# A change to a kernel

A Trainium2 kernel in raw Bass for eight cores. Each change is traced through the code before it is run; then its result is given, and at the end why.

## The inputs

From the reference program:

~~~python
D_MODEL = 1024
BATCH = 16
SEQ = 2048
DEPTH = 2
DEC_BATCH = 8
DEC_SEQ = 32
PAST_LEN = 2048
CHUNK = 64
W_ATTN = D_MODEL // 4
W_CONV = D_MODEL // 4
W_GMLP = D_MODEL // 4
W_POOL = D_MODEL // 4
MIX_WIDTH = W_ATTN + W_CONV + W_GMLP + W_POOL
HEAD_DIM = 64
N_Q_HEADS = W_ATTN // HEAD_DIM
N_KV_HEADS = 2
Q_PER_KV = N_Q_HEADS // N_KV_HEADS
KV_WIDTH = N_KV_HEADS * HEAD_DIM
WINDOW = 128
WINDOW_CHUNKS = WINDOW // CHUNK
ROPE_THETA = 500000.0
ROT_DIM = HEAD_DIM // 4
CONV_WIDTH = 3
GMLP_CHUNK = 128
GMLP_GROUPS = 4
GMLP_GROUP_DIM = W_GMLP // GMLP_GROUPS
POOL_WINDOWS = (2, 4, 8, 16)
POOL_GROUP_DIM = W_POOL // len(POOL_WINDOWS)
POOL_HIST = max(POOL_WINDOWS) - 1
D_FF = 2816
FFN_CONV_WIDTH = 3
NORM_EPS = 1e-6
PROJ_WIDTH = W_ATTN + 2 * KV_WIDTH + 3 * W_CONV + 2 * W_GMLP + W_POOL
kernel_name = 'hybrid_streaming_encoder_step'
def setup_inputs(seed: int = 0) -> dict:
    key = jax.random.key(seed)
    ks = jax.random.split(key, 24)
    f32 = jnp.float32
    def nrm(k, shape, s):
        return jax.random.normal(k, shape, f32) * s
    return {
        'x_prompt': nrm(ks[0], (BATCH, SEQ, D_MODEL), 1.0),
        'x_sample': nrm(ks[1], (DEC_BATCH, DEC_SEQ, D_MODEL), 1.0),
        'cache_attn_k': nrm(ks[2], (DEC_BATCH, DEPTH, WINDOW, N_KV_HEADS, HEAD_DIM), 1.0),
        'cache_attn_v': nrm(ks[3], (DEC_BATCH, DEPTH, WINDOW, N_KV_HEADS, HEAD_DIM), 1.0),
        'state_conv': nrm(ks[4], (DEC_BATCH, DEPTH, CONV_WIDTH - 1, W_CONV), 1.0),
        'state_pool': nrm(ks[5], (DEC_BATCH, DEPTH, POOL_HIST, W_POOL), 1.0),
        'state_ffn_conv': nrm(ks[6], (DEC_BATCH, DEPTH, FFN_CONV_WIDTH - 1, 2 * D_FF), 1.0),
        'g_mix': 1.0 + nrm(ks[7], (DEPTH, D_MODEL), 0.01),
        'w_in': nrm(ks[8], (DEPTH, D_MODEL, PROJ_WIDTH), D_MODEL ** -0.5),
        'attn_sink': nrm(ks[9], (DEPTH, N_Q_HEADS), 0.5),
        'conv_w': nrm(ks[10], (DEPTH, CONV_WIDTH, W_CONV), CONV_WIDTH ** -0.5),
        'gmlp_ln_g': 1.0 + nrm(ks[11], (DEPTH, W_GMLP), 0.01),
        'gmlp_ln_b': nrm(ks[12], (DEPTH, W_GMLP), 0.01),
        'gmlp_w': nrm(ks[13], (DEPTH, GMLP_GROUPS, GMLP_CHUNK, GMLP_CHUNK), GMLP_CHUNK ** -0.5),
        'gmlp_b': nrm(ks[14], (DEPTH, GMLP_GROUPS, GMLP_CHUNK), 0.01),
        'pool_w': nrm(ks[15], (DEPTH, len(POOL_WINDOWS), POOL_GROUP_DIM, POOL_GROUP_DIM), POOL_GROUP_DIM ** -0.5),
        'pool_scale': 1.0 + nrm(ks[16], (DEPTH, W_POOL), 0.01),
        'w_out': nrm(ks[17], (DEPTH, MIX_WIDTH, D_MODEL), MIX_WIDTH ** -0.5),
        'g_ffn': 1.0 + nrm(ks[18], (DEPTH, D_MODEL), 0.01),
        'w_up': nrm(ks[19], (DEPTH, D_MODEL, 2 * D_FF), D_MODEL ** -0.5),
        'ffn_conv_w': nrm(ks[20], (DEPTH, FFN_CONV_WIDTH, 2 * D_FF), FFN_CONV_WIDTH ** -0.5),
        'w_down': nrm(ks[21], (DEPTH, D_FF, D_MODEL), D_FF ** -0.5),
        'g_final': 1.0 + nrm(ks[22], (D_MODEL,), 0.01),
    }
~~~

## The kernel

This version passes the check below. Parts that the changes do not touch are left out, as marked.

~~~python
import numpy as np
from contextlib import ExitStack
import concourse.bass as bass
import concourse.mybir as mybir
from concourse.bass_utils import run_bass_kernel_spmd
F32 = mybir.dt.float32
BF16 = mybir.dt.bfloat16
AF = mybir.ActivationFunctionType
AX = mybir.AxisListType
ALU = mybir.AluOpType
NCORES = 8
D = 1024
# ... lines 13 to 22 left out
NUT = NJ
NDT = 16
NFT = NUT + NDT
NST = 16
# ... lines 27 to 38 left out
def _rope_tables(pos):
# ... lines 40 to 45 left out
    ct = np.ones((128, T), np.float32)
# ... lines 47 to 125 left out
    def inc(self, *key):
        self.n += self.step
        assert key not in self.val, key
        self.val[key] = self.n
        return self.sem, self.step
    def at(self, *key):
        return self.sem, 1 if self.known is None else self.known[key]
class Ring:
    def __init__(self, bufs):
        self.bufs, self.keys, self.place = bufs, [], {}
    def add(self, *key):
        self.place[key] = len(self.keys)
        self.keys.append(key)
    def buf(self, *key):
        return self.bufs[self.place[key] % len(self.bufs)]
    def slot(self, *key):
        return self.place[key] % len(self.bufs)
    def before(self, *key):
        n = self.place[key] - len(self.bufs)
        return self.keys[n] if n >= 0 else None
class Part:
    def __init__(self, i, x, m):
        u, l = CHAIN[i]
        self.i, self.x, self.u, self.l, self.sm, self.id = i, x, u, l, x == 1, (i, x)
# ... lines 150 to 159 left out
        self.xT = m["xT"][3 if sm else u % 3]
# ... lines 161 to 177 left out
        return [1] if self.first and qb == 0 else [0, 1]
    def col(self, base, i=0):
        return self.l * C_LAYER + base + i
def final_x(i):
# ... lines 182 to 194 stand in the diff
        parts = self.c.parts
        self.setup()
        for s in range(NST + 2):
            mp = parts[s] if s < NST else []
            fp = parts[s - 1] if 1 <= s <= NST else []
            op = parts[s - 2] if s >= 2 and CHAIN[s - 2][1] == 1 else []
            self.start(s, mp, fp)
            if s == 0:
                self.opening(mp)
                continue
# ... lines 205 to 212 stand in the diff
        for q in [q[0] for q in self.c.parts if q[0].u == p.u + 3 and q[0].l == 0]:
            self.x_load(q, c)
    def start(self, s, mp, fp):
        if mp:
            self.tables(mp[0])
    def opening(self, mp):
        main, samp = mp
        for k in range(4):
            self.norm_sq(main, "M", k)
            self.norm_sum(main, "M", k)
        self.norm_rs(main, "M")
# ... lines 224 to 226 left out
        for k in range(8):
            self.norm_hn(main, "M", k)
        self.proj_q(main, 0)
        self.proj_q(main, 1)
        self.proj_k(main)
        for k in range(4):
            self.norm_sq(samp, "M", k)
            self.norm_sum(samp, "M", k)
        self.norm_rs(samp, "M")
        self.conv(main, 0)
        for k in range(8):
            self.norm_hn(samp, "M", k)
        self.scores(main, 0)
        self.exps(main, 0)
        self.proj_q(samp, 0)
        self.proj_q(samp, 1)
        self.proj_k(samp)
# ... lines 244 to 252 left out
        self.proj_u(main, 0)
        self.proj_u(main, 1)
        self.gelu_u(main)
        for tb in range(4):
            self.value(main, tb)
        self.pool_in(main, 0)
        self.pool_in(main, 1)
        self.scores(main, 2)
        self.attend(main, 0)
        self.value_rs(main)
# ... lines 263 to 265 left out
        self.value_ln(main, 0)
        self.value_ln(main, 1)
# ... lines 268 to 273 left out
        self.value_ln(main, 2)
        self.value_ln(main, 3)
        self.pool_mean(main, 0)
# ... lines 277 to 280 left out
        self.pool_out(main, 0)
        self.pool_mean(main, 1)
        self.proj_u(samp, 0)
        self.proj_u(samp, 1)
        self.gelu_u(samp)
        self.attend(main, 3)
        self.back(main, 2)
        self.pool_out(main, 1)
        self.gate(main, 0)
        self.gate(main, 1)
        self.back(main, 3)
        self.gate(main, 2)
        self.gate(main, 3)
# ... lines 294 to 297 left out
        self.pool_in(samp, 0)
        self.pool_in(samp, 1)
# ... lines 300 to 302 left out
        self.value(samp, 0)
# ... lines 304 to 308 left out
        self.pool_mean(samp, 0)
        self.pool_mean(samp, 1)
        self.out(main, 3)
        self.norm_sq(main, "F", 1)
        self.norm_sum(main, "F", 0)
        self.value_rs(samp)
        self.value_ln(samp, 0)
        self.attend(samp, 0)
        self.pool_out(samp, 0)
        self.pool_out(samp, 1)
# ... lines 319 to 322 left out
        self.norm_sum(main, "F", 1)
        self.gate(samp, 0)
# ... lines 325 to 327 left out
        self.norm_sum(main, "F", 2)
        for c in range(4):
            self.out(samp, c)
        self.norm_sum(main, "F", 3)
# ... lines 332 to 337 left out
        for k in range(4):
            self.norm_sq(samp, "F", k)
            self.norm_sum(samp, "F", k)
# ... lines 341 to 346 left out
    def conv(self, p, hf):
        self.conv_h(p, hf)
        self.conv_c(p, hf)
        self.conv_b(p, hf)
    def f_next(self, s, t):
        n = (s - 1) * NFT + t
        for k in (n + 7, n + 3):
            if (k < WIDE) == (k == n + 7):
                self.f_load(1 + k // NFT, k % NFT)
    def slot_up(self, s, j, mp, fp, op):
# ... lines 357 to 362 stand in the diff
            self.f_next(s, j)
            self.up(fp[0], j)
            if s > 1 or j >= 4:
                self.f_store(s, j)
        if j == 1:
# ... lines 368 to 370 left out
        if op and 2 <= j < 10:
            self.fin_y(op[0], j - 2)
        if op and 3 <= j < 11:
            self.fin_store(op[0], j - 3)
        if len(op) > 1 and j == 3:
# ... lines 376 to 381 stand in the diff
        if s == 2 and j == 5:
            self.state_mix(mp[1])
# ... lines 384 to 389 stand in the diff
                self.norm_sq(p, "M", j - 4)
        if j == 9:
            self.norm_rs(main, "M")
        if 10 <= j < 14:
            self.norm_hn(main, "M", 2 * (j - 10))
            self.norm_hn(main, "M", 2 * (j - 10) + 1)
        if j == 13 and both:
            self.norm_rs(mp[1], "M")
            for k in range(8):
                self.norm_hn(mp[1], "M", k)
        for p in mp:
            if j == 14:
                self.proj_q(p, 0)
        for p in mp:
            if j == 14:
                self.proj_q(p, 1)
            if j == 15:
                self.proj_k(p)
        if both:
            if j in (17, 19):
                for p in mp:
                    self.conv_h(p, (j - 17) // 2)
                    self.conv_c(p, (j - 17) // 2)
                    self.conv_b(p, (j - 17) // 2)
        else:
            if j in (16, 18):
                self.conv_h(main, (j - 16) // 2)
                self.conv_c(main, (j - 16) // 2)
            if j in (17, 19):
                self.conv_b(main, (j - 17) // 2)
# ... lines 420 to 422 left out
        for p in mp:
            if j in (20, 21):
                self.proj_u(p, j - 20)
# ... lines 426 to 437 left out
    def slot_down(self, s, d, mp, fp):
        if mp and d == 14:
            self.norm_sum(mp[0], "F", 3)
            for k in range(4 * len(mp) - 4):
                self.norm_sum(mp[1], "F", k)
# ... lines 443 to 463 left out
                self.down(p, d)
                if p.last and d == 4:
                    self.state_save("f", p)
            self.f_store(s, NUT + d)
# ... lines 468 to 473 stand in the diff
        if s == 3 and d == 4:
            for k in range(8):
                self.x_load(self.c.parts[4][0], k)
        if d == 0:
            if both:
                self.state_save("k", mp[1])
            for p in mp:
                self.gelu_u(p)
            for tb in range(4):
                self.value(main, tb)
        if d == 2:
            self.value_rs(main)
# ... lines 486 to 490 left out
        if d == 1:
            self.pool_in(main, 0)
# ... lines 493 to 496 left out
        if d == 2:
            self.pool_in(main, 1)
# ... lines 499 to 502 left out
        if d == 2:
            self.value_ln(main, 0)
            self.value_ln(main, 1)
        if d == 3:
            self.value_ln(main, 2)
            self.value_ln(main, 3)
        if d == 4:
            self.pool_mean(main, 0)
        if d == 5:
            self.gate(main, 0)
            self.gate(main, 1)
            if both:
                self.pool_in(mp[1], 0)
                self.scores(mp[1], 0)
                self.exps(mp[1], 0)
        if d == 6:
            self.pool_out(main, 0)
            self.gate(main, 2)
            self.gate(main, 3)
            self.pool_mean(main, 1)
            if both:
                self.value(mp[1], 0)
# ... lines 525 to 527 left out
                self.pool_in(mp[1], 1)
        if d == 7:
            self.history(main)
            self.pool_out(main, 1)
            self.out(main, 0)
            if both:
                self.turn(mp[1], 0)
                self.pool_mean(mp[1], 0)
                self.m_load(s, 10)
                self.value_rs(mp[1])
                self.value_ln(mp[1], 0)
        if d == 8:
            if both:
                self.attend(mp[1], 0)
                self.pool_mean(mp[1], 1)
                self.pool_out(mp[1], 0)
            self.m_store(s, 8)
        if d == 9:
            if both:
                self.gate(mp[1], 0)
                self.pool_out(mp[1], 1)
# ... lines 549 to 566 left out
        if 11 <= d < 14:
            self.norm_sum(main, "F", d - 11)
# ... lines 569 to 576 left out
        if 0 <= d - 10 - len(mp) + 1 < 3 and s + 1 < NST:
            self.m_load(s + 1, d - 10 - len(mp) + 1)
        if d == 13 and both:
            for k in range(4):
                self.norm_sq(mp[1], "F", k)
    def norm_hn_all(self, p, kind):
        for k in range(8):
            self.norm_hn(p, kind, k)
# ... lines 585 to 590 stand in the diff
    def value(self, p, tb):
        if p.last and tb == p.nb - 1:
            self.c.ring["stg"].add("v", *p.id)
    def scores(self, p, qb):
        self.c.ring["Pn"].add(*p.id, qb)
        self.c.ring["ast"].add(*p.id, qb)
    def turn(self, p, qb):
        for hh in range(2):
            self.c.ring["PT"].add(*p.id, qb, hh)
    def attend(self, p, qb):
        self.c.ring["On"].add(*p.id, qb)
    def fin_sq(self, p, c):
        if c == 7:
            self.c.ring["sq"].add("Y", *p.id, 0)
class TensorE(Engine):
    BANKS = {"nf": [7], "sx": [7], "s": [4, 5, 6]}
    def __init__(self, e, c):
        super().__init__(e, c)
        self.freed = [()] * 8
        self.count = {"up": 0, "dn": 0, "nf": 0, "m": 0, "sx": 0, "s": 0}
        self.mixer = [4, 5, 6, 7]
    def bank(self, kind, key, *freed_by):
        ring = self.mixer if kind == "m" else self.pairs if kind == "up" else self.pairs[0:2] if kind == "dn" else self.BANKS[kind]
# ... lines 614 to 630 left out
    def norm_sum(self, p, kind, k):
        e, s = self.e, self.s
        if k == 0:
            self.bank("s" if kind == "F" and p.i == 0 and p.sm else "nf" if kind == "F" and not p.sm or p.id == (0, 1) else "m", ("norm", kind) + p.id, s.dve_norm.at(kind, *p.id, 7))
        b = self.m["ps"][self.c.bank[("norm", kind) + p.id]]
# ... lines 636 to 642 stand in the diff
        wt = self.c.m_tile(p.i, block // 2)
        b = self.bank("m", (name,) + p.id, freed)
        if not split:
            e.wait_ge(*self.s.dve_norm.at("M", *p.id, 7))
        for k in range(8):
            if split:
                e.wait_ge(*self.s.dve_norm.at("M", *p.id, k))
# ... lines 650 to 652 left out
    def proj_q(self, p, X):
        self.proj(p, "Q%d" % X, X, self.s.dve_mix.at("Q%d" % X, "shuf", *p.id), split=X == 0)
    def proj_k(self, p):
        self.proj(p, "K", 2, self.s.dve_mix.at("K", "shuf", *p.id))
    def conv_h(self, p, hf):
        self.proj(p, "H%d" % hf, 3 + 3 * hf, self.s.act_mix.at("H", hf, *p.id))
    def conv_c(self, p, hf):
        self.proj(p, "C%d" % hf, 4 + 3 * hf, self.s.dve_mix.at("C", hf, *p.id))
    def conv_b(self, p, hf):
        self.proj(p, "B%d" % hf, 5 + 3 * hf, self.s.dve_mix.at("B", hf, *p.id))
    def proj_u(self, p, hf):
        self.proj(p, "U%d" % hf, 9 + hf, self.s.act_mix.at("U", hf, *p.id))
    def value(self, p, tb):
# ... lines 666 to 673 left out
        for k in (0, 2, 1, 3, 4, 5, 6, 7):
            h = p.hnM[:, k, tb * 128:tb * 128 + nt]
            if k == 2:
                e.matmul(b[0:nt, 0:256], lhsT=h, rhs=wa[:, 1792:2048], start=False, stop=False)
                e.matmul(b[0:nt, 256:384], lhsT=h, rhs=wb[:, 0:128], start=False, stop=False)
                continue
# ... lines 680 to 682 left out
    def gate(self, p, tb):
# ... lines 684 to 698 left out
    def pool_in(self, p, hf):
        self.proj(p, "P%d" % hf, 14 + hf, self.s.act_mix.at("P", hf, *p.id))
    def pool_out(self, p, hf):
# ... lines 702 to 725 left out
    def turn(self, p, qb):
        e, s, nq = self.e, self.s, 2 * p.qw
        pn = self.c.ring["Pn"].buf(*p.id, qb)
# ... lines 729 to 739 left out
    def attend(self, p, qb):
# ... lines 741 to 748 left out
        for hh in range(2):
            e.wait_ge(*s.act_mix.at("T", *p.id, qb, hh))
            pt = self.c.ring["PT"].buf(*p.id, qb, hh)
# ... lines 752 to 756 left out
    def back(self, p, qb):
# ... lines 758 to 760 left out
        on = self.c.ring["On"].buf(*p.id, qb)
# ... lines 762 to 765 left out
    def out(self, p, c):
# ... lines 767 to 771 left out
        b = self.bank("m", ("wo",) + p.id + (c,), s.dve_x.at("wo", *p.id, c))
# ... lines 773 to 810 left out
    def down(self, p, d):
        if p.x:
            self.down_part(p, d, 0, HK // 2)
        self.down_part(p, d, HK // 2, HK).then_inc(*self.s.pe_ffn.inc("dn", *p.id, d))
    def down_part(self, p, d, k0, k1):
# ... lines 816 to 819 left out
        if half == 0 and k0 == 0:
            self.bank("dn", ("dn",) + p.id + (c,), s.dve_x.at("dn", *p.id, c))
        b = self.m["ps"][self.c.bank[("dn",) + p.id + (c,)]]
# ... lines 823 to 827 left out
    def fin_sum(self, p):
        e, s = self.e, self.s
        b = self.bank("m", ("norm", "Y") + p.id, s.dve_fin.at("y", *p.id, 7))
        e.wait_ge(*s.pool_fin.at("acc", *p.id, 7))
        e.matmul(b[:, 0:p.n], lhsT=self.m["ones"][:, :], rhs=self.c.ring["sq"].buf("Y", *p.id, 0)[:, 0:p.n], start=True, stop=True).then_inc(*s.pe_norm.inc("Y", *p.id, 0))
class ScalarE(Engine):
    def act(self, out, in_, func, **kw):
        return self.e.activation(out=out, in_=in_, func=func, **kw)
# ... lines 836 to 840 left out
    def norm_sq(self, p, kind, k):
        e, s, n = self.e, self.s, p.n
        hn = p.hnM if kind == "M" else p.hnF
        hv = hn[:].bitcast(F32)
        if k == 0 and p.prev:
            if kind == "M":
                e.wait_ge(*s.pe_mix.at("P1", *p.prev))
            else:
                e.wait_ge(*s.pe_ffn.at("up", *p.prev, NJ - 1, 1))
        if k >= 2:
            e.wait_ge(*s.pool_norm.at(kind, *p.id, k - 2))
        if k == 0 and kind == "M" and self.c.fin_in(p):
            e.wait_ge(*s.pool_fin.at("acc", *self.c.fin_in(p), 7))
        for z in range(2):
            i, c = 2 * (k % 2) + z, 2 * k + z
            if kind == "F":
                e.wait_ge(*s.dve_x.at("wo", *p.id, c))
            elif p.l == 1:
                e.wait_ge(*s.dve_x.at("dn", p.i - 2, p.x, c))
            else:
# ... lines 861 to 872 stand in the diff
    def proj_k(self, p):
        if p.last:
            e, s = self.e, self.s
            e.wait_ge(*s.dve_mix.at("K", "sum", *p.id))
            if p.same:
# ... lines 878 to 884 left out
    def conv_h(self, p, hf):
        e, s = self.e, self.s
        e.wait_ge(*s.pe_mix.at("H%d" % hf, *p.id))
        before = self.c.conv_before(p, hf)
        if before:
            e.wait_ge(*s.dve_mix.at("C", before[0], *before[1]))
        self.act(self.m["SC"][3][:, 0:p.n], self.ps("H%d" % hf, *p.id)[:, 0:p.n], AF.Copy).then_inc(*s.act_mix.inc("H", hf, *p.id))
    def gelu_u(self, p):
# ... lines 893 to 898 left out
    def value(self, p, tb):
# ... lines 900 to 913 left out
    def value_rs(self, p):
# ... lines 915 to 917 left out
        self.act(lnr[0:nt, 0:nb], self.m["mv"][0:nt, 0:nb, 1], AF.Ln, bias=self.m["colt"][0:nt, C_EPS:C_EPS + 1], scale=1.0).then_inc(*s.act_mix.inc("lnl", *p.id))
        e.wait_ge(*s.act_mix.at("lnl", *p.id))
        self.act(lnr[0:nt, 0:nb], lnr[0:nt, 0:nb], AF.Exp, scale=-0.5).then_inc(*s.act_mix.inc("lnr", *p.id))
    def pool_in(self, p, hf):
# ... lines 922 to 927 left out
    def pool_out(self, p, hf):
# ... lines 929 to 933 left out
        self.act(p.mixT[:, 6 + hf, 0:p.n], self.ps("W", hf, *p.id)[:, 0:p.n], AF.Identity, scale=self.m["colt"][:, k:k + 1]).then_inc(*s.act_mix.inc("W", hf, *p.id))
    def exps(self, p, qb):
        e, s, nq, ne = self.e, self.s, 2 * p.qw, len(p.eos)
        wins = p.windows(qb)
        stat, ring = self.c.ring["ast"].buf(*p.id, qb), self.c.ring["Pn"]
        pn = ring.buf(*p.id, qb)
        e.wait_ge(*s.dve_mix.at("neg", *p.id, qb))
        for hh in range(2):
# ... lines 942 to 945 left out
            self.act(st[0:nq, 0:ne, 0], st[0:nq, 0:ne, 1], AF.Exp, bias=self.m["colt"][0:nq, sc:sc + 1], scale=1.0).then_inc(*s.act_mix.inc("sink", *key))
            if ring.before(*p.id, qb):
                e.wait_ge(*s.pe_mix.at("T", *ring.before(*p.id, qb), hh))
            for eo in p.eos:
                w0, w1 = wins[eo]
                ins = self.act(pn[0:nq, eo, hh, w0:w1], bv[0:nq, eo, 0:w1 - w0], AF.Exp, bias=st[0:nq, eo, 1:2], scale=0.125, accum_out=st[0:nq, eo, 2:3])
            ins.then_inc(*s.act_mix.inc("S", *key))
    def turn(self, p, qb):
        e, s, nq = self.e, self.s, 2 * p.qw
        ring = self.c.ring["PT"]
        for hh in range(2):
            key = p.id + (qb, hh)
            pt = ring.buf(*key)
            e.wait_ge(*s.pe_mix.at("T", *key))
            if ring.before(*key):
                e.wait_ge(*s.pe_mix.at("O", *ring.before(*key)[:3]))
# ... lines 962 to 973 left out
    def up(self, p, j):
        e, s, m, n = self.e, self.s, self.m, p.n
        cc, ct = self.c.ring[p.cc], self.c.ring[p.ct1]
        c = cc.buf(*p.id, j)
        if cc.before(*p.id, j):
            e.wait_ge(*s.pool_ffn.at("act", *cc.before(*p.id, j)))
        for h in range(2):
# ... lines 981 to 985 left out
            self.act(c[:, h, 0:n], self.up_ps(p, j, h)[:, 0:n], AF.Identity, scale=m["colt"][:, k:k + 1]).then_inc(*s.act_ffn.inc("c", *p.id, j, h))
        if ct.before(*p.id, j):
            e.wait_ge(*s.pool_ffn.at("sum", *ct.before(*p.id, j)))
        k = p.col(C_FCW) + (NJ + j) * 3 + 1
        self.act(ct.buf(*p.id, j)[:, 0:n - 1], self.up_ps(p, j, 1)[:, 0:n - 1], AF.Identity, scale=m["colt"][:, k:k + 1]).then_inc(*s.act_ffn.inc("t1", *p.id, j))
        if j > 0:
            self.up_tail(p, j - 1)
    def up_tail(self, p, j):
        e, s, n = self.e, self.s, p.n
        c = self.c.ring[p.cc].buf(*p.id, j)
# ... lines 996 to 1000 left out
            e.wait_ge(*s.pool_ffn.at("halo", *p.id, j))
        self.act(c[:, 0, 0:n], c[:, 0, 0:n], AF.Silu).then_inc(*s.act_ffn.inc("silu", *p.id, j))
    def fin_sq(self, p, c):
        e, s = self.e, self.s
# ... lines 1005 to 1013 stand in the diff
        e.wait_ge(*s.pe_norm.at("Y", *p.id, 0))
        self.act(b[:, 0:n], b[:, 0:n], AF.Ln, bias=self.m["colt"][:, C_EPS:C_EPS + 1], scale=1.0).then_inc(*s.act_fin.inc("ln", *p.id))
        e.wait_ge(*s.act_fin.at("ln", *p.id))
        self.act(b[:, 0:n], b[:, 0:n], AF.Exp, scale=-0.5).then_inc(*s.act_fin.inc("rs", *p.id))
class VectorE(Engine):
# ... lines 1019 to 1023 left out
    def setup(self):
        e, s, m = self.e, self.s, self.m
        e.memset(m["ones"][:], 1.0).then_inc(*s.dve_mix.inc("ones"))
# ... lines 1027 to 1031 left out
    def halo(self, p):
# ... lines 1033 to 1046 left out
        e.wait_ge(*s.dve_ffn.at("h1", *p.id))
        e.tensor_tensor(out=p.hcon[:, :, :, 0], in0=p.hcon[:, :, :, 0], in1=m["htmp"][:], op=ALU.add).then_inc(*s.dve_ffn.inc("hcon", *p.id))
    def norm_hn(self, p, kind, c):
        e, s, m, n = self.e, self.s, self.m, p.n
        hn = p.hnM if kind == "M" else p.hnF
# ... lines 1052 to 1057 stand in the diff
        b = self.ps(name, *p.id)
        a0, a1 = m["SC"][0], m["SC"][1]
        if self.c.rope_before(name, p):
            e.wait_ge(*s.dve_mix.at(*self.c.rope_before(name, p)))
        e.wait_ge(*s.pe_mix.at(name, *p.id))
# ... lines 1063 to 1070 left out
        return e.tensor_tensor(out=dst, in0=a0, in1=a1, op=ALU.add)
    def proj_q(self, p, X):
# ... lines 1073 to 1085 left out
    def proj_k(self, p):
# ... lines 1087 to 1093 left out
        else:
            if p.i > 0:
                e.wait_ge(*s.dve_mix.at("pooled", 1, p.i - 1, final_x(p.i - 1)))
            if p.x and self.c.part(p.i, 0).last:
# ... lines 1098 to 1100 left out
    def conv_c(self, p, hf):
# ... lines 1102 to 1121 left out
        e.scalar_tensor_tensor(out=sc4[:, 0:n], in0=pp[:, hf, 14:14 + n], scalar=w[1], in1=sc4[:, 0:n], op0=ALU.mult, op1=ALU.add).then_inc(*s.dve_mix.inc("c1", *key))
        e.wait_ge(*s.dve_mix.at("c1", *key))
        e.scalar_tensor_tensor(out=sc4[:, 0:n], in0=pp[:, hf, 13:13 + n], scalar=w[0], in1=sc4[:, 0:n], op0=ALU.mult, op1=ALU.add).then_inc(*s.dve_mix.inc("c0", *key))
# ... lines 1125 to 1128 left out
    def conv_b(self, p, hf):
# ... lines 1130 to 1135 left out
    def value(self, p, tb):
        e, s, m, nt = self.e, self.s, self.m, p.nt
        if p.last and tb == p.nb - 1:
            ring = self.c.ring["stg"]
            e.wait_ge(*s.pe_mix.at("V", *p.id, tb))
            if ring.before("v", *p.id):
                e.wait_ge(*s.st_stg[ring.slot("v", *p.id)].at(*ring.before("v", *p.id)))
            e.wait_ge(*s.act_mix.at("V", *p.id, tb))
            e.tensor_copy(out=ring.buf("v", *p.id)[0:nt, :], in_=self.ps("V", *p.id, tb)[0:nt, 0:128]).then_inc(*s.dve_state.inc("v", *p.id))
# ... lines 1145 to 1148 left out
    def value_rs(self, p):
# ... lines 1150 to 1153 left out
    def value_ln(self, p, tb):
# ... lines 1155 to 1158 left out
        if p.sm:
            lnb = m["bct"][0:nt, 256:512]
            e.wait_ge(*s.pool_mix.at("lng", *p.id, tb))
            e.tensor_tensor(out=gv, in0=gv, in1=lnb, op=ALU.add).then_inc(*s.dve_mix.inc("lnb", *p.id, tb))
    def gate(self, p, tb):
# ... lines 1164 to 1171 left out
    def pool_in(self, p, hf):
# ... lines 1173 to 1182 left out
    def pool_mean(self, p, hf):
# ... lines 1184 to 1201 left out
    def scores(self, p, qb):
# ... lines 1203 to 1205 left out
        ring = self.c.ring["ast"]
        st = ring.buf(*p.id, qb)
        if ring.before(*p.id, qb):
            e.wait_ge(*s.dve_mix.at("On", *ring.before(*p.id, qb)))
# ... lines 1210 to 1222 left out
    def softmax(self, p, qb):
        e, s, nq, ne = self.e, self.s, 2 * p.qw, len(p.eos)
        st = self.c.ring["ast"].buf(*p.id, qb)
        e.wait_ge(*s.act_mix.at("S", *p.id, qb, 1))
        e.tensor_tensor(out=st[0:nq, :, 0:ne, 3], in0=st[0:nq, :, 0:ne, 2], in1=st[0:nq, :, 0:ne, 0], op=ALU.add).then_inc(*s.dve_mix.inc("den", *p.id, qb))
        e.wait_ge(*s.dve_mix.at("den", *p.id, qb))
        e.reciprocal(out=st[0:nq, :, 0:ne, 3], in_=st[0:nq, :, 0:ne, 3]).then_inc(*s.dve_mix.inc("inv", *p.id, qb))
    def attend(self, p, qb):
        e, s, nq, ne = self.e, self.s, 2 * p.qw, len(p.eos)
        ring = self.c.ring["On"]
        st = self.c.ring["ast"].buf(*p.id, qb)
        if ring.before(*p.id, qb):
            e.wait_ge(*s.pe_mix.at("OT", *ring.before(*p.id, qb)))
# ... lines 1236 to 1239 left out
        e.tensor_tensor(out=ring.buf(*p.id, qb)[0:nq, 0:ne], in0=ov[0:nq, 0:ne], in1=inv, op=ALU.mult).then_inc(*s.dve_mix.inc("On", *p.id, qb))
# ... lines 1241 to 1257 left out
    def out(self, p, c):
        e, s, n = self.e, self.s, p.n
        e.wait_ge(*s.pe_mix.at("wo", *p.id, c))
        e.tensor_tensor(out=p.xT[:, c, 0:n], in0=self.ps("wo", *p.id, c)[:, 0:n], in1=p.xT[:, c, 0:n], op=ALU.add).then_inc(*s.dve_x.inc("wo", *p.id, c))
    def up(self, p, j):
        e, s, m, n = self.e, self.s, self.m, p.n
        c = self.c.ring[p.cc].buf(*p.id, j)
# ... lines 1265 to 1271 left out
        e.scalar_tensor_tensor(out=c[:, 0, 1:n], in0=b0[:, 0:n - 1], scalar=tap[:, 0, j, 1:2], in1=c[:, 0, 1:n], op0=ALU.mult, op1=ALU.add).then_inc(*s.dve_ffn.inc("tap1", *p.id, j))
        e.wait_ge(*s.dve_ffn.at("tap1", *p.id, j))
        e.scalar_tensor_tensor(out=c[:, 0, 2:n], in0=b0[:, 0:n - 2], scalar=tap[:, 0, j, 0:1], in1=c[:, 0, 2:n], op0=ALU.mult, op1=ALU.add).then_inc(*s.dve_ffn.inc("taps", *p.id, j, 0))
        e.wait_ge(*s.act_ffn.at("t1", *p.id, j))
        e.scalar_tensor_tensor(out=c[:, 1, 2:n], in0=b1[:, 0:n - 2], scalar=tap[:, 1, j, 0:1], in1=c[:, 1, 2:n], op0=ALU.mult, op1=ALU.add).then_inc(*s.dve_ffn.inc("taps", *p.id, j, 1))
# ... lines 1277 to 1282 left out
        if p.sm:
            e.wait_ge(*s.dve_ffn.at("taps", *p.id, j, 1))
            e.tensor_tensor(out=c[:, :, 0:2], in0=c[:, :, 0:2], in1=p.hcon[:, :, j, :], op=ALU.add).then_inc(*s.dve_ffn.inc("hadd", *p.id, j))
    def down(self, p, d):
        if d % 2:
            e, s, n, c = self.e, self.s, p.n, d // 2
            e.wait_ge(*s.pe_ffn.at("dn", *p.id, d))
            e.tensor_tensor(out=p.xT[:, c, 0:n], in0=self.ps("dn", *p.id, c)[:, 0:n], in1=p.xT[:, c, 0:n], op=ALU.add).then_inc(*s.dve_x.inc("dn", *p.id, c))
    def fin_y(self, p, c):
        e, s, m, n = self.e, self.s, self.m, p.n
        if c == 0:
            e.wait_ge(*s.act_fin.at("rs", *p.id))
        e.scalar_tensor_tensor(out=p.xT[:, c, 0:n], in0=p.xT[:, c, 0:n], scalar=m["colt"][:, C_GFIN + c:C_GFIN + c + 1], in1=self.ps("norm", "Y", *p.id)[:, 0:n], op0=ALU.mult, op1=ALU.mult).then_inc(*s.dve_fin.inc("y", *p.id, c))
class GpSimd(Engine):
    def fin_sq(self, p, c):
        if c == 0:
# ... lines 1299 to 1305 stand in the diff
        if c == 7 and ring.before("Y", *p.id, 0):
# ... lines 1307 to 1313 stand in the diff
    def done(self, sig, *key):
        self.last = sig, key
        return sig.inc(*key)
    def settle(self):
        sig, key = self.last
        self.e.wait_ge(*sig.at(*key))
    def whole(self):
        if self.last and self.last[1][0] == "win" and self.last[1][-1] == "end":
            self.settle()
    def setup(self):
        e, s, m, c = self.e, self.s, self.m, self.c
        e.wait_ge(*c.x_landed(c.parts[0][0], 3))
# ... lines 1326 to 1352 left out
    def f_load(self, s, t):
        c = self.c
        if s > NST or not cast(s - 1):
# ... lines 1356 to 1361 left out
    def norm_sq(self, p, kind, k):
        e, s, n = self.e, self.s, p.n
        ring = self.c.ring["sq"]
        hv = (p.hnM if kind == "M" else p.hnF)[:].bitcast(F32)
        v = [hv[:, 2 * i:2 * i + 2, :].rearrange("p a b -> p (a b)") for i in (2 * (k % 2), 2 * (k % 2) + 1)]
        if ring.before(kind, *p.id, k):
            e.wait_ge(*s.pe_norm.at(*ring.before(kind, *p.id, k)))
        e.wait_ge(*s.act_norm.at("sq", kind, *p.id, 2 * k + 1))
        self.whole()
        self.add(ring.buf(kind, *p.id, k)[:, 0:n], v[0][:, 0:n], v[1][:, 0:n]).then_inc(*self.done(s.pool_norm, kind, *p.id, k))
    def value_ln(self, p, tb):
# ... lines 1373 to 1378 left out
        self.whole()
        self.add(gv, gv, lng, ALU.mult).then_inc(*self.done(s.pool_mix, "lng", *p.id, tb))
        if p.sm:
            e.wait_ge(*s.dve_mix.at("lnb", *p.id, tb))
            e.tensor_copy(out=vb[0:nt, :], in_=gv).then_inc(*self.done(s.pool_mix, "vln", *p.id, tb))
        else:
            e.wait_ge(*s.pool_mix.at("lng", *p.id, tb))
            self.add(vb[0:nt, :], gv, lnb).then_inc(*self.done(s.pool_mix, "vln", *p.id, tb))
    def pool_in(self, p, hf):
# ... lines 1388 to 1393 left out
        if hf == 0:
# ... lines 1395 to 1397 left out
            else:
                kx = (p.i, final_x(p.i))
                e.wait_ge(*s.dve_mix.at("K", "sum" if self.c.part(*kx).last else "k", *kx))
# ... lines 1401 to 1403 left out
            self.add(s2[HI, 1:W], pp[HI, hf, 1:W], pp[HI, hf, 0:W - 1]).then_inc(*self.done(s.pool_mix, "win", *key, 2))
            self.settle()
            self.add(SC[0][LO, 1:W], pp[LO, hf, 1:W], pp[LO, hf, 0:W - 1]).then_inc(*self.done(s.pool_mix, "win", *key, 1))
            e.wait_ge(*s.pool_mix.at("win", *key, 1))
            self.add(SC[0][HI, 3:W], s2[HI, 3:W], s2[HI, 1:W - 2]).then_inc(*self.done(s.pool_mix, "win", *key, "end"))
        else:
            if p.x:
                e.wait_ge(*s.dve_mix.at("pooled", 1, p.i, 0))
            else:
                e.wait_ge(*s.dve_mix.at("B", 1, p.i, final_x(p.i)))
                for kx in [(p.i, x) for x in range(final_x(p.i) + 1) if self.c.part(p.i, x).last]:
# ... lines 1415 to 1417 left out
            self.whole()
            self.add(s2[:, 1:W], pp[:, hf, 1:W], pp[:, hf, 0:W - 1]).then_inc(*self.done(s.pool_mix, "win", *key, 2))
            e.wait_ge(*s.pool_mix.at("win", *key, 2))
            self.add(s4[:, 3:W], s2[:, 3:W], s2[:, 1:W - 2]).then_inc(*self.done(s.pool_mix, "win", *key, 4))
            e.wait_ge(*s.pool_mix.at("win", *key, 4))
            self.add(s8[HI, 7:W], s4[HI, 7:W], s4[HI, 3:W - 4]).then_inc(*self.done(s.pool_mix, "win", *key, 8))
            e.wait_ge(*s.pool_mix.at("win", *key, 8))
            self.add(SC[2][LO, 7:W], s4[LO, 7:W], s4[LO, 3:W - 4]).then_inc(*self.done(s.pool_mix, "win", *key, 9))
            e.wait_ge(*s.pool_mix.at("win", *key, 9))
            self.add(SC[2][HI, 15:W], s8[HI, 15:W], s8[HI, 7:W - 8]).then_inc(*self.done(s.pool_mix, "win", *key, "end"))
    def up(self, p, j):
        e, s, n = self.e, self.s, p.n
        c = self.c.ring[p.cc].buf(*p.id, j)
        t1 = self.c.ring[p.ct1].buf(*p.id, j)
# ... lines 1432 to 1434 left out
        self.whole()
        if not p.first and not p.sm:
            if j == 0:
                e.wait_ge(*s.dve_ffn.at("hcon", *p.id))
            self.add(c[:, :, 0:2], c[:, :, 0:2], p.hcon[:, :, j, :]).then_inc(*self.done(s.pool_ffn, "halo", *p.id, j))
            e.wait_ge(*s.pool_ffn.at("halo", *p.id, j))
        e.wait_ge(*s.act_ffn.at("t1", *p.id, j))
        self.add(c[:, 1, 1:n], c[:, 1, 1:n], t1[:, 0:n - 1]).then_inc(*self.done(s.pool_ffn, "sum", *p.id, j))
        if j > 0:
            self.up_tail(p, j - 1)
    def up_tail(self, p, j):
        e, s, n = self.e, self.s, p.n
        c = self.c.ring[p.cc].buf(*p.id, j)
        if j == 0 and p.prev:
            e.wait_ge(*s.pe_ffn.at("dn", *p.prev, NDT - 1))
# ... lines 1450 to 1453 left out
        self.whole()
        self.add(p.act[:, j, 0:n], c[:, 0, 0:n], c[:, 1, 0:n], ALU.mult).then_inc(*self.done(s.pool_ffn, "act", *p.id, j))
class SyncE(Engine):
# ... lines 1457 to 1462 left out
    def x_load(self, p, k):
# ... lines 1464 to 1469 left out
        self.e.dma_start(out=p.xT[:, k, :], in_=c.d["x_p"][p.b][p.t0 // U][:, k, :]).then_inc(*self.s.ld_x[p.u % 3][k].inc(p.u, k))
    def tables(self, p):
# ... lines 1472 to 1479 left out
        if p.i == 0:
            for name, src in (("tsc", c.d["tab_s"][0]), ("tss", c.d["tab_s"][1])):
                e.dma_start(out=m[name][:], in_=src).then_inc(*s.ld_const.inc(name))
            e.dma_start(out=m["xT"][3][:], in_=c.d["x_s"]).then_inc(*s.ld_const.inc("xs"))
# ... lines 1484 to 1492 left out
    def proj_k(self, p):
# ... lines 1494 to 1498 left out
    def state_save(self, kind, p):
        e, s, m, d = self.e, self.s, self.m, self.c.d
        dst = d["o_s" + self.STATE[kind]][0][p.l] if p.sm else d["o_p" + self.STATE[kind]][p.b][p.l]
        if kind == "v":
            ring = self.c.ring["stg"]
            e.wait_ge(*s.dve_state.at("v", *p.id))
            e.dma_start(out=dst, in_=ring.buf("v", *p.id)[0:p.nt, :]).then_inc(*s.st_stg[ring.slot("v", *p.id)].inc("v", *p.id))
# ... lines 1506 to 1521 left out
    def value_ln(self, p, tb):
# ... lines 1523 to 1548 left out
    def f_load(self, s, t):
        c = self.c
        if s > NST or cast(s - 1):
# ... lines 1552 to 1566 left out
    def fin_store(self, p, c):
        e, s, d = self.e, self.s, self.c.d
        e.wait_ge(*s.dve_fin.at("y", *p.id, c))
        if p.sm:
            e.dma_start(out=d["y_s"][0], in_=p.xT[:]).then_inc(*s.st_ys.inc(*p.id))
            return
        e.dma_start(out=d["y_p"][p.b][p.t0 // U][:, c, :], in_=p.xT[:, c, :]).then_inc(*s.st_y[c].inc(p.u))
    def end(self):
        e, s = self.e, self.s
        for done in s.st_y + s.st_stg + [s.st_state[k] for k in ("k", "c", "p", "f")]:
            e.wait_ge(done.sem, done.n)
# ... lines 1578 to 1581 left out
class Context:
    def __init__(self, m, d, s):
        self.m, self.d, self.s, self.bank = m, d, s, {}
        self.parts = [[Part(i, x, m) for x in range(final_x(i) + 1)] for i in range(NST)]
        self.ring = {"sq": Ring(m["sq"]), "cc": Ring(m["cc"]), "ct": Ring(m["ct"]), "ccs": Ring(m["ccs"]), "cts": Ring(m["cts"]), "stg": Ring(m["stg"]),
                     "Pn": Ring(m["Pn"]), "On": Ring(m["On"]), "ast": Ring(m["ast"]), "PT": Ring(m["PT"])}
        self.mring = [(0, k) for k in (0, 1, 2)] + [(i, k) for i in range(1, NST) for k in range(NMT)]
        wide = [m["xT"][2][:, 2 * q:2 * q + 2, :].rearrange("p a b -> p (a b)").bitcast(BF16) for q in range(4)]
        self.fbuf = m["wF"] + wide
        self.mat = {k: n for n, k in enumerate(self.mring)}
    def part(self, i, x):
# ... lines 1593 to 1599 stand in the diff
        return i == 0 and 3 <= k < 7
    def m_in_act(self, i, k):
        return i == 0 and k >= 7
    def m_tile(self, i, k):
        if self.m_in_f(i, k):
# ... lines 1605 to 1624 left out
    def m_done(self, i, k):
# ... lines 1626 to 1630 left out
        return s.pe_mix.at({0: "Q1", 1: "H0", 2: "B0", 3: "C1", 4: "U0", 7: "P1"}[k], *y)
    def m_free(self, i, k):
        if i == 0:
            return []
        before = self.mring[self.mat[i, k] - 3]
        return [self.m_done(*before)] + ([self.m_st(*before).at("m", *before)] if cast(before[0]) else [])
# ... lines 1637 to 1657 left out
    def f_done(self, n):
        i, k = 1 + n // NFT, n % NFT
        y = (i - 1, final_x(i - 1))
        done = self.s.pe_ffn.at("up", *y, k, 1) if k < NUT else self.s.pe_ffn.at("dn", *y, k - NUT)
        return [done] + ([self.f_st(i, k).at("f", i, k)] if cast(i - 1) else [])
    def rope_before(self, name, p):
        order = [(n, q) for n in ("Q0", "Q1", "K") for q in self.parts[p.i]] if p.i else [(n, q) for q in self.parts[0] for n in ("Q0", "Q1", "K")]
        at = order.index((name, p))
# ... lines 1666 to 1677 left out
    def fin_in(self, p):
        if p.i >= 2 and CHAIN[p.i - 2][1] == 1:
            return (p.i - 2, 0)
        return None
# ... lines 1682 to 1691 left out
def emit(known):
    nc = bass.Bass("TRN2", target_bir_lowering=False)
    def din(name, shape):
        return nc.dram_tensor(name, list(shape), F32, kind="ExternalInput").ap()
    def dout(name, shape):
        return nc.dram_tensor(name, list(shape), F32, kind="ExternalOutput").ap()
# ... lines 1698 to 1710 left out
    with ExitStack() as es:
# ... lines 1712 to 1715 left out
        def ring(name, n, shape, dt=F32):
            return [sb(f"{name}{i}", shape, dt) for i in range(n)]
        m = {
            "xT": ring("xT", 3, (128, 8, U)) + [sb("xTs", (128, 8, DEC_SEQ))],
# ... lines 1720 to 1730 left out
            "sq": ring("sq", 2, (128, U), BF16),
# ... lines 1732 to 1762 left out
            "ones": sb("ones_bf", (128, 128), BF16),
# ... lines 1764 to 1779 left out
        s.pe_mix, s.pe_ffn, s.pe_norm = (signal(n) for n in ("pemix", "peffn", "penorm"))
        s.act_mix, s.act_ffn, s.act_norm, s.act_fin = (signal(n) for n in ("actmix", "actffn", "actnorm", "actfin"))
        s.dve_mix, s.dve_ffn, s.dve_norm, s.dve_fin, s.dve_state, s.dve_x = (signal(n) for n in ("dvemix", "dveffn", "dvenorm", "dvefin", "dvestate", "dvex"))
        s.pool_mix, s.pool_ffn, s.pool_norm, s.pool_fin = (signal(n) for n in ("poolmix", "poolffn", "poolnorm", "poolfin"))
# ... lines 1784 to 1806 left out
    def inc(self, *key):
        return self.of[key if len(key) > 1 else key[0]].inc(*key)
    def at(self, *key):
        return self.of[key if len(key) > 1 else key[0]].at(*key)
# ... lines 1811 to 1853 left out
~~~

## The check

Each version is built for the chip and then run in the instruction-level simulator with its race detector on. The run must end, and the outputs must be finite and agree with the reference within bounds. A version can fail by a data race, a semaphore race, a deadlock, NaN or inf, wrong values, a read of memory that it has not written, or a refusal by the build. The simulator fills memory that was never written with NaN and refuses most reads of bytes that still belong to an earlier tile.

## Change 1, to the kernel above

~~~diff
--- before.py
+++ after.py
@@ -182,13 +182,17 @@
     return 1 if i in (0, 2) else 0
 def cast(i):
     return i in (0, 2)
+def early(p):
+    return p.x == 0 and p.i >= 2 and p.i != 4
+def sums(p, kind):
+    return 1 if kind == "M" and early(p) else 4
 class Engine:
     def __init__(self, e, c):
         self.e, self.c, self.m, self.s = e, c, c.m, c.s
     def piece(self, *a):
         return None
     setup = fin_sq = fin_sum = fin_rs = fin_y = fin_store = x_load = state_mix = state_ffn = state_save = norm_sq = norm_sum = norm_rs = norm_hn = tables = piece
-    proj_q = proj_k = conv_h = conv_c = conv_b = proj_u = gelu_u = value = value_rs = value_ln = gate = pool_in = pool_mean = pool_out = piece
+    norm_acc = proj_q = proj_k = conv_h = conv_c = conv_b = proj_u = gelu_u = value = value_rs = value_ln = gate = pool_in = pool_mean = pool_out = piece
     scores = exps = softmax = turn = attend = back = history = out = up = up_tail = halo = down_first = down = piece
     opening_stores = first_tiles = m_load = f_load = f_store = m_store = end = piece
     def program(self):
@@ -205,8 +209,6 @@
             for j in range(NJ):
                 self.slot_up(s, j, mp, fp, op)
             for d in range(NDT):
-                if op and d % 2 == 0:
-                    self.x_next(op[0], d // 2)
                 self.slot_down(s, d, mp, fp)
         self.end()
     def x_next(self, p, c):
@@ -357,6 +359,8 @@
         if j == 0:
             for p in op:
                 self.fin_sq(p, 7)
+            if mp and early(mp[0]):
+                self.norm_acc(mp[0], 7)
         if fp:
             if len(fp) > 1 and j:
                 self.up(fp[1], j - 1)
@@ -376,6 +380,8 @@
             for c in range(8):
                 self.fin_y(op[1], c)
             self.fin_store(op[1], 7)
+        if op and 11 <= j < 19:
+            self.x_next(op[0], j - 11)
         if not mp:
             return
         main, both = mp[0], len(mp) > 1
@@ -384,6 +390,10 @@
         if j < 3:
             self.m_store(s, j)
         for p in mp:
+            if early(p):
+                if j == 3:
+                    self.norm_sum(p, "M", 0)
+                continue
             if 6 <= j < 10:
                 self.norm_sum(p, "M", j - 6)
             if 4 <= j < 8:
@@ -468,6 +478,10 @@
         if fp and fp[0].l == 1 and d % 2 and d >= 3:
             for p in fp:
                 self.fin_sq(p, (d - 3) // 2)
+        if s + 1 < NST and early(self.c.part(s + 1, 0)):
+            q = self.c.part(s + 1, 0)
+            if d >= 2 and d % 2 == q.l:
+                self.norm_acc(q, (d - 2 - q.l) // 2)
         if not mp:
             return
         main, both = mp[0], len(mp) > 1
@@ -585,6 +599,9 @@
 class Places(Engine):
     def norm_sq(self, p, kind, k):
         self.c.ring["sq"].add(kind, *p.id, k)
+    def norm_acc(self, p, c):
+        if c == 7:
+            self.c.ring["sq"].add("M", *p.id, 0)
     def up(self, p, j):
         self.c.ring[p.cc].add(*p.id, j)
         self.c.ring[p.ct1].add(*p.id, j)
@@ -636,7 +653,7 @@
         if p.i == 0 and k == 0:
             e.wait_ge(*s.dve_mix.at("ones"))
         e.wait_ge(*s.pool_norm.at(kind, *p.id, k))
-        e.matmul(b[:, 0:p.n], lhsT=self.m["ones"][:, :], rhs=self.c.ring["sq"].buf(kind, *p.id, k)[:, 0:p.n], start=k == 0, stop=k == 3).then_inc(*s.pe_norm.inc(kind, *p.id, k))
+        e.matmul(b[:, 0:p.n], lhsT=self.m["ones"][:, :], rhs=self.c.ring["sq"].buf(kind, *p.id, k)[:, 0:p.n], start=k == 0, stop=k == sums(p, kind) - 1).then_inc(*s.pe_norm.inc(kind, *p.id, k))
     def proj(self, p, name, block, freed, split=False):
         e, n = self.e, p.n
         e.wait_ge(*self.c.m_landed(p.i, block // 2))
@@ -861,12 +878,23 @@
                 e.wait_ge(*self.c.x_landed(p, c))
             v = hv[:, 2 * i:2 * i + 2, :].rearrange("p a b -> p (a b)")
             self.act(v[:, 0:n], p.xT[:, c, 0:n], AF.Square).then_inc(*s.act_norm.inc("sq", kind, *p.id, c))
+    def norm_acc(self, p, c):
+        e, s, n = self.e, self.s, p.n
+        if c == 0:
+            e.wait_ge(*s.pe_mix.at("P1", p.i - 1, 0))
+        if c >= 2:
+            e.wait_ge(*s.pool_norm.at("acc", *p.id, c - 1))
+        if p.l == 1:
+            e.wait_ge(*s.dve_x.at("dn", p.i - 2, 0, c))
+        else:
+            e.wait_ge(*self.c.x_landed(p, c))
+        self.act(self.c.part_of(p, 2 if c else 3), p.xT[:, c, 0:n], AF.Square).then_inc(*s.act_norm.inc("sq", "M", *p.id, c))
     def norm_rs(self, p, kind):
         e, s, n = self.e, self.s, p.n
         b = self.ps("norm", kind, *p.id)
         if p.i == 0 and p.x == 0 and kind == "M":
             e.wait_ge(*s.ld_const.at("colt"))
-        e.wait_ge(*s.pe_norm.at(kind, *p.id, 3))
+        e.wait_ge(*s.pe_norm.at(kind, *p.id, sums(p, kind) - 1))
         self.act(b[:, 0:n], b[:, 0:n], AF.Ln, bias=self.m["colt"][:, C_EPS:C_EPS + 1], scale=1.0 / D).then_inc(*s.act_norm.inc("ln", kind, *p.id))
         e.wait_ge(*s.act_norm.at("ln", kind, *p.id))
         self.act(b[:, 0:n], b[:, 0:n], AF.Exp, scale=-0.5).then_inc(*s.act_norm.inc("rs", kind, *p.id))
@@ -1005,9 +1033,9 @@
         if c == 0:
             e.wait_ge(*s.pe_mix.at("P1", *(p.id if p.sm else (min(p.i + 1, NST - 1), 0))))
         if c >= 2:
-            e.wait_ge(*s.pool_fin.at("acc", *p.id, max(c - 2, 1)))
+            e.wait_ge(*s.pool_fin.at("acc", *p.id, c - 1))
         e.wait_ge(*s.dve_x.at("dn", *p.id, c))
-        self.act(self.c.fin_part(p, c % 2), p.xT[:, c, 0:p.n], AF.Square, scale=D ** -0.5).then_inc(*s.act_fin.inc("sq", *p.id, c))
+        self.act(self.c.part_of(p, 0 if c else 1), p.xT[:, c, 0:p.n], AF.Square, scale=D ** -0.5).then_inc(*s.act_fin.inc("sq", *p.id, c))
     def fin_rs(self, p):
         e, s, n = self.e, self.s, p.n
         b = self.ps("norm", "Y", *p.id)
@@ -1052,6 +1080,8 @@
         k = p.col(C_GMIX if kind == "M" else C_GFFN, c)
         if c == 0:
             e.wait_ge(*s.act_norm.at("rs", kind, *p.id))
+            if kind == "M" and early(p) and self.c.fin_in(p):
+                e.wait_ge(*s.pool_fin.at("acc", *self.c.fin_in(p), 7))
         e.scalar_tensor_tensor(out=hn[:, c, 0:n], in0=p.xT[:, c, 0:n], scalar=m["colt"][:, k:k + 1], in1=self.ps("norm", kind, *p.id)[:, 0:n], op0=ALU.mult, op1=ALU.mult).then_inc(*s.dve_norm.inc(kind, *p.id, c))
     def rope(self, p, name, dst, split):
         e, s, m, n = self.e, self.s, self.m, p.n
@@ -1299,7 +1329,7 @@
             return
         e, s, n = self.e, self.s, p.n
         ring = self.c.ring["sq"]
-        acc = self.c.fin_part(p, 2)
+        acc = self.c.part_of(p, 1)
         e.wait_ge(*s.act_fin.at("sq", *p.id, c))
         if c > 1:
             e.wait_ge(*s.pool_fin.at("acc", *p.id, c - 1))
@@ -1307,7 +1337,23 @@
             e.wait_ge(*s.pe_norm.at(*ring.before("Y", *p.id, 0)))
         self.whole()
         out = ring.buf("Y", *p.id, 0)[:, 0:n] if c == 7 else acc
-        self.add(out, self.c.fin_part(p, 0) if c == 1 else acc, self.c.fin_part(p, c % 2)).then_inc(*self.done(s.pool_fin, "acc", *p.id, c))
+        self.add(out, acc, self.c.part_of(p, 0)).then_inc(*self.done(s.pool_fin, "acc", *p.id, c))
+    def norm_acc(self, p, c):
+        if c == 0:
+            return
+        e, s, n = self.e, self.s, p.n
+        ring = self.c.ring["sq"]
+        acc = self.c.part_of(p, 3)
+        e.wait_ge(*s.act_norm.at("sq", "M", *p.id, c))
+        if c > 1:
+            e.wait_ge(*s.pool_norm.at("acc", *p.id, c - 1))
+        if c == 7 and ring.before("M", *p.id, 0):
+            e.wait_ge(*s.pe_norm.at(*ring.before("M", *p.id, 0)))
+        self.whole()
+        if c < 7:
+            self.add(acc, acc, self.c.part_of(p, 2)).then_inc(*self.done(s.pool_norm, "acc", *p.id, c))
+        else:
+            self.add(ring.buf("M", *p.id, 0)[:, 0:n], acc, self.c.part_of(p, 2)).then_inc(*self.done(s.pool_norm, "M", *p.id, 0))
     def add(self, out, a, b, op=ALU.add):
         return self.e.tensor_tensor(out=out, in0=a, in1=b, op=op)
     last = None
@@ -1593,7 +1639,7 @@
         return self.parts[i][x]
     def x_landed(self, p, k):
         return self.s.ld_const.at("xs") if p.sm else self.s.ld_x[p.u % 3][k].at(p.u, k)
-    def fin_part(self, p, z):
+    def part_of(self, p, z):
         hv = self.parts[0][p.x].hnM[:].bitcast(F32)
         return hv[:, 2 * z:2 * z + 2, :].rearrange("p a b -> p (a b)")[:, 0:p.n]
     def m_in_f(self, i, k):
~~~

### Trace

**Step 1, hunks in order.**
- `early(p)`: main parts with i ≥ 2 except 4. `sums`: 1 or 4 matmuls.
- `norm_acc` joins the no-op list.
- `x_next` leaves the down loop and goes to `slot_up`, j 11 to 18.
- At j = 0, `norm_acc(mp[0], 7)` follows `fin_sq(p, 7)`.
- Early parts skip `norm_sq`; their one `norm_sum` is at j = 3.
- `slot_down` squares chunks 0 to 6 of part s+1.
- Places adds one "sq" entry, `("M", i, 0, 0)`.
- The PE `stop` and the `norm_rs` wait use `sums`.
- ScalarE `norm_acc` writes quarters 3 and 2 of `hnM`.
- `fin_sq` now uses quarters 1 and 0, with a wait at c-1.
- `norm_hn` gains the `pool_fin` wait.
- GpSimd `fin_sq` accumulates in place; `norm_acc` is new. `fin_part` becomes `part_of`.

**Step 2, layout.** `part_of` bitcasts bf16 `hnM` to fp32. Quarter z takes rows 2z and 2z+1, thus n fp32 values. The four quarters are disjoint: 0 and 1 serve the final norm, 2 and 3 the next mixer norm. The samples use `parts[0][1].hnM`. The operands are SBUF fp32 for ScalarE and GpSimd, legal on both, with no PSUM operand on GpSimd.

**Step 3, final sum by hand.** c = 0 writes quarter 1. c = 1 writes quarter 0. Pool c = 1 waits for `sq` 1, adds quarter 0 into quarter 1, and signals `acc` 1. ScalarE c = 2 waits `acc` 1 before overwriting quarter 0. A middle trip, c = 4, waits `acc` 3, the last reader of quarter 0. c = 7 waits `acc` 6, and Pool writes the sum to the bf16 ring buffer. Pool's read-after-write on quarter 1 waits explicitly for c > 1. `sq` 0 is covered by the later count of the same ScalarE signal; the Trainium skill calls that queue strict FIFO. All eight squares are added once.

**Step 4, mixer sum.** Quarter 3 receives c = 0 and quarter 2 the rest. Pool c = 1 signals `("acc", i, 0, 1)`, and ScalarE c = 2 waits for exactly that key. Trip 6 signals `acc` 6, and ScalarE trip 7 waits for it. Pool trip 7 signals `("M", i, 0, 0)`, which PE `norm_sum` k = 0 awaits. PE uses start and stop both true; `norm_rs` waits for index 0. No caller asks for k = 1 of an early part, because of `continue`. The scale 1/D remains in `norm_rs`, so the value agrees.

**Step 5, which chunk exists when.** The printed mapping of parts to units (`p.i - 2`, `q.u == p.u + 3`, `i != 4`) fits pairs of units, layer 0 then layer 1. For l = 1, s = 1 squares part 2: d = 3 gives c = 0 and d = 15 gives c = 6, and `down` finishes chunk c at d = 2c+1. The wait `dve_x.at("dn", p.i - 2, 0, c)` names the real key. c = 7 comes at j = 0 of the next s, after d = 15. For l = 0, d = 2 gives c = 0 and d = 14 gives c = 6; `x_landed` guards the data.

**Step 6, are the loads issued before ScalarE waits for them?** Part 5 is unit 3, squared at s = 4 from d = 2. Its loads come from op = part 2 (unit 0) at s = 4, j = 11 to 18. Under the old place, d = 2c, they would still have preceded it only just; now all precede. Part 9 loads at s = 8, again before d = 2. Part 4 loads at s = 3, d = 4, which would be late, and `early` excludes it. The last `fin_store` is at j = 10, so chunk 7's load at j = 18 is behind its store on the sync queue; the body's store wait (1464 to 1469) is left out and unchanged.

**Step 7, overwriting `hnM` while PE reads it.** ScalarE c = 0 waits `P1` of part s, main. `value` (d = 0) and `P0` (d = 1) are earlier on PE, whose matmuls complete in program order. `value(mp[1], 0)` at d = 6 reads the sample's buffer. The final norm's c = 0 waits the same `P1`.

**Step 8, `norm_hn` over the quarters.** Quarters 2 and 3: `rs` waits for pe_norm, that for Pool 7, the last reader. Quarters 0 and 1: the new DVE wait on `("acc", fin_in, 7)` replaces the one skipped with `norm_sq`. Part 4 keeps `norm_sq` with its ScalarE wait. The PE reads of part s-1 reach DVE through ScalarE's `P1` wait, then Pool, PE and `rs`.

**Step 9, the clamped tail.** Final part 15 at s = 16 waits `P1` of part 15, which says nothing of final part 14. Can its c = 0 overwrite quarter 1 while Pool still adds part 14's c = 7? ScalarE ran `fin_rs` of part 14 earlier, and that waits for pe_norm Y, which follows `acc` 7. Its call sits in left-out lines, but `fin_y` from j = 2 needs it before d = 3. Ordered.

**Step 10, the "sq" ring.** At s = 5 the entries are F4 k = 2, F4 k = 3, Y3, M5. Y3 waits F4 k = 2, M5 waits F4 k = 3; both sums are issued by d = 14 of s = 4. Places adds Y then M, as Pool runs them. The next F entry waits Y3, whose sum comes early in s = 5.

**Step 11, queue cycles.** At d = 2 with l = 0, `norm_acc` 0 sits on ScalarE before that slot's `value_rs` and `pool_in` 1, and waits for a `P1` that PE issues later in d = 2. Does PE need, before `P1`, a ScalarE result queued behind this wait? `pool_in` 0 and the value evacuations belong to d = 0 and 1. Lines 486 to 490 may hold attention pieces at d = 2; they and the bank lines 614 to 630 are left out. The printed lines show no cycle, but this stays open. For l = 1 it starts at d = 3, after `P1`.

**Step 12, PSUM at j = 3.** The allocation order stays: final sum, then main M, then sample M. The bank is held three slots longer; `bank` carries the freeing signal, so sharing is ordered. Whether `up` borrows that bank meanwhile is in left-out lines.

**Step 13, weighing.** Sums, keys, loads and reuse of quarters all close. The riskiest new access is ScalarE's write of quarter 3 during the down slots, closed by `e.wait_ge(*s.pe_mix.at("P1", p.i - 1, 0))`. The remaining danger is a deadlock at that same wait at d = 2, or from the longer bank hold; nothing printed establishes either. The forecast is a pass.

Verdict before the run: it passes the check (chance of passing: 66 in 100).

### Result

The version passed the check. It also gave the right result on a Trainium2 chip.

## Why change 1 passed

A near version deadlocked:

~~~text
DeadlockException: Deadlock detected!
simulate(): machine quiescent with 5 timeline(s) still parked — deadlock:
  Core 0: PL waits for PE, PE waits for PL.
  Core 0: PL is stuck at I-34213 (EventSemaphore, just before kernel.py:1358): penorm (Sem102) is 25 and must be >= 27. PE I-2704 (Matmult, kernel.py:656) would add 1, but comes 1 instruction after I-2703, where PE is stuck; 88 more instructions would add to it.
  Core 0: PE is stuck at I-2703 (EventSemaphore, just before kernel.py:656): poolnorm (Sem115) is 32 and must be >= 33. PL I-34215 (TensorTensor, kernel.py:1358) would add 1, but comes 2 instructions after I-34213, where PL is stuck; 150 more instructions would add to it.
[cut]
~~~

From that version to this one:

~~~diff
--- before.py
+++ after.py
@@ -392,5 +392,5 @@
         for p in mp:
             if early(p):
-                if j == 8:
+                if j == 3:
                     self.norm_sum(p, "M", 0)
                 continue
~~~

The place most easily broken is the two-buffer "sq" ring at s = 2, the only step where an early main part has a sample part beside it. The ring order there is main M, sample k = 0, sample k = 1, so sample k = 1 reuses the main sum's buffer. Pool's `norm_sq` therefore waits for the main matmul through `ring.before`.

With `if j == 3:` PE issues that matmul as penorm 25, before the sample sums of j = 6 to 9, so the wait can be met.

In the near version, `if j == 8:` puts it behind sample k = 0 and k = 1. Parts 0 and 1 give penorm 24; sample k = 0 makes 25, sample k = 1 would make 26 and the main sum 27. On Pool, 24, six "acc" signals, main M and sample k = 0 make 32; sample k = 1 would make 33. The message shows exactly this: Pool at 25 needing 27, PE at 32 needing 33. It names no sums; the recount identifies them. The rule comes from the code: a buffer's reader must be issued on PE before any PE wait that depends on its next writer.

The trace in hindsight. The safe ring reuse was only partly traced. Step 10 walks s = 5 and never s = 2, where main M, sample 0 and sample 1 meet in two buffers; step 12 treats j = 3 as a bank question only. Step 7 is false in "The final norm's c = 0 waits the same `P1`": for a sample the code waits for `p.id`, the sample's own `P1`. The other recounted numbers hold. Steps 6, 9, 11 and 12 touched left-out lines; the simulator and chip runs found no failure from the d = 2 wait or the longer bank hold.

To carry over. When a sum over a small ring is moved or its entries change, list the ring order for every step, above all the step with a sample part, and check that PE issues each buffer's reader before it waits for that buffer's next writer.
